# A change to a kernel

A Trainium2 kernel in raw Bass. Each change is traced through the code before it is run; then its result is given, and at the end why.

## The inputs

From the reference program:

~~~python
D_MODEL = 1024
BATCH = 1
SEQ = 1024
DEPTH = 1
DEC_BATCH = 1
DEC_SEQ = 64
PAST_LEN = 128
CHUNK = 64
SB_HEADS = 8
SB_HEAD_DIM = 128
SB_WIDTH = SB_HEADS * SB_HEAD_DIM
Q_BLOCK = 128
HG_HEADS = 8
HG_KEY_DIM = 128
HG_VAL_DIM = 128
HG_KEY_WIDTH = HG_HEADS * HG_KEY_DIM
HG_VAL_WIDTH = HG_HEADS * HG_VAL_DIM
HG_BLOCK = CHUNK // 4
LB_FLOOR = 1e-30
N_EXPERTS = 64
TOP_K = 8
N_GROUPS = 8
TOPK_GROUPS = 4
D_EXPERT = 256
D_SHARED = 256
ROUTE_SCALE = 2.5
EXPERT_BLOCK = 128
NEG_BIG = -1e9
ALPHA = (2 * DEPTH) ** 0.25
BETA = (8 * DEPTH) ** -0.25
LN_EPS = 1e-5
RMS_EPS = 1e-6
IN_SPLITS = (SB_WIDTH, SB_WIDTH, SB_WIDTH, HG_KEY_WIDTH, HG_KEY_WIDTH, HG_VAL_WIDTH, HG_VAL_WIDTH, D_MODEL, D_MODEL)
IN_WIDTH = sum(IN_SPLITS)
kernel_name = "stickbreak_hgrn2_moe_deepnorm_stream"
F32 = jnp.float32
_drawn_inputs = setup_inputs
def setup_inputs(seed: int = 0) -> dict:
    key = jax.random.key(seed)
    ks = jax.random.split(key, 24)
    def nrm(k, shape, scale):
        return jax.random.normal(k, shape, F32) * scale
    col_scale = jnp.asarray(np.concatenate(
        [np.full((s,), BETA if i in (2, 5) else 1.0, np.float32) for i, s in enumerate(IN_SPLITS)]))
    return {
        "x_prompt": nrm(ks[0], (BATCH, SEQ, D_MODEL), 1.0),
        "x_sample": nrm(ks[1], (DEC_BATCH, DEC_SEQ, D_MODEL), 1.0),
        "cache_sb_k": nrm(ks[2], (DEPTH, DEC_BATCH, PAST_LEN, SB_HEADS, SB_HEAD_DIM), 1.0),
        "cache_sb_v": nrm(ks[3], (DEPTH, DEC_BATCH, PAST_LEN, SB_HEADS, SB_HEAD_DIM), BETA),
        "state_hgrn": nrm(ks[4], (DEPTH, DEC_BATCH, HG_HEADS, HG_KEY_DIM, HG_VAL_DIM), 0.5),
        "ln_in_g": 1.0 + nrm(ks[5], (D_MODEL,), 0.02),
        "ln_in_b": nrm(ks[6], (D_MODEL,), 0.02),
        "w_in": nrm(ks[7], (DEPTH, D_MODEL, IN_WIDTH), D_MODEL ** -0.5) * col_scale,
        "w_out": nrm(ks[8], (DEPTH, SB_WIDTH, D_MODEL), SB_WIDTH ** -0.5 * BETA),
        "hg_norm": 1.0 + nrm(ks[9], (DEPTH, HG_VAL_DIM), 0.02),
        "hg_lb_logits": nrm(ks[10], (DEPTH, HG_KEY_WIDTH), 0.1),
        "ln1_g": 1.0 + nrm(ks[11], (DEPTH, D_MODEL), 0.02),
        "ln1_b": nrm(ks[12], (DEPTH, D_MODEL), 0.02),
        "w_router": nrm(ks[13], (DEPTH, D_MODEL, N_EXPERTS), D_MODEL ** -0.5),
        "router_bias": nrm(ks[14], (DEPTH, N_EXPERTS), 0.01),
        "w_exp_gate": nrm(ks[15], (DEPTH, N_EXPERTS, D_MODEL, D_EXPERT), D_MODEL ** -0.5),
        "w_exp_up": nrm(ks[16], (DEPTH, N_EXPERTS, D_MODEL, D_EXPERT), D_MODEL ** -0.5),
        "w_exp_down": nrm(ks[17], (DEPTH, N_EXPERTS, D_EXPERT, D_MODEL), D_EXPERT ** -0.5 * BETA),
        "w_sh_gate": nrm(ks[18], (DEPTH, D_MODEL, D_SHARED), D_MODEL ** -0.5),
        "w_sh_up": nrm(ks[19], (DEPTH, D_MODEL, D_SHARED), D_MODEL ** -0.5),
        "w_sh_down": nrm(ks[20], (DEPTH, D_SHARED, D_MODEL), D_SHARED ** -0.5 * BETA),
        "ln2_g": 1.0 + nrm(ks[21], (DEPTH, D_MODEL), 0.02),
        "ln2_b": nrm(ks[22], (DEPTH, D_MODEL), 0.02),
    }
def setup_inputs(seed=0):
    import zlib
    import numpy as np
    out = dict(_drawn_inputs(seed))
    spreads = {}
    factors = {'cache_sb_k': 3.578, 'state_hgrn': 8.0, 'hg_norm': 3.02, 'ln2_g': 2.749, 'ln2_b': 2.828}
    for name, (base, spread) in spreads.items():
        noise = np.random.default_rng([zlib.crc32(name.encode()), seed]).standard_normal(out[name].shape)
        drawn = base * np.exp(spread * noise) if base else spread * noise
        out[name] = __import__('jax').numpy.asarray(drawn.astype(out[name].dtype))
    for name, factor in factors.items():
        out[name] = (out[name] * factor).astype(out[name].dtype)
    return out
~~~

## The kernel

This version passes the check below. Parts that the changes do not touch are left out, as marked.

~~~python
from contextlib import ExitStack
import concourse.bass as bass
import numpy as np
from concourse import mybir
F32 = mybir.dt.float32
I32 = mybir.dt.int32
U32 = mybir.dt.uint32
F32R = mybir.dt.float32r
ACT = mybir.ActivationFunctionType
ALU = mybir.AluOpType
AX = mybir.AxisListType
P = 128
D = 1024
KT = D // P
SEQ, DEC, PAST = 1024, 64, 128
T = SEQ + DEC
NT = (T + P - 1) // P
# ... lines 18 to 24 left out
LN_EPS, RMS_EPS = 1e-5, 1e-6
# ... lines 26 to 41 left out
LEVELS = [1, 2, 4, 8, 16, 32, 64]
NL = len(LEVELS)
CHUNKS = [(0, 368), (368, 368), (736, 352)]
(C_SQ, C_SK, C_SV, C_HQ, C_HF, C_HI, C_HG, C_GS, C_GH) = range(0, 9 * D, D)
def rows(t):
    return P if t < NT - 1 else T - P * (NT - 1)
# ... lines 48 to 78 left out
def split_low(dve, lo, x, hi):
    return dve.tensor_tensor(lo, x, hi.bitcast(F32), ALU.subtract)
# ... lines 81 to 93 left out
def build(nc, a, o):
    ctx = ExitStack()
    with ctx:
        def sb(name, shape, dt=F32):
            return ctx.enter_context(nc.sbuf_tensor(name, shape, dt))
# ... lines 99 to 106 left out
        st = sb("st", [P, 2, 20])
        before = sb("before", [P, P])
# ... lines 109 to 118 left out
        def first_experts(stack, suffix):
            return [stack.enter_context(nc.sbuf_tensor(n + suffix, shape, dt)) for n, shape, dt in (
# ... lines 121 to 127 left out
        def msb(name, shape, dt=F32):
            return mix_ctx.enter_context(nc.sbuf_tensor(name, shape, dt))
# ... lines 130 to 165 left out
class Weights:
    def __init__(self, nc, name):
        self.nc, self.name = nc, name
    def __enter__(self):
        self.stack = ExitStack()
        self.raw = self.stack.enter_context(self.nc.sbuf_tensor(self.name + "_raw", [P, 2, KT, P], F32))
        self.high, self.low = (self.stack.enter_context(self.nc.sbuf_tensor(self.name + n, [P, 2, KT, P], F32R))
# ... lines 173 to 190 left out
class MixerSteps:
    def __init__(self):
        self.list, self.groups, self.last, self.at = [], [], [], {}
# ... lines 194 to 216 left out
        self.count, done = [], [0, 0]
        for n, (kind, _, _) in enumerate(self.list):
            e = 0 if kind == "N" else n % 2
            done[e] += 1
            self.count.append((e, done[e]))
# ... lines 222 to 225 left out
    def add(self, entries):
        lo = len(self.list)
        for kind, h, i in entries:
            if kind in COLUMNS and i == 0:
                self.groups.append((kind, h))
                self.last.append(None)
            if kind in COLUMNS:
                self.last[self.groups.index((kind, h))] = len(self.list) + 1
# ... lines 234 to 243 left out
def mixer(nc, a, o, xn_d, st, xT, woh, wol, ps, ident, ones, before, trir, cap, masks, lbc, small, mT_d):
    S = MixerSteps()
    UN = attention_units()
    NU = len(UN)
    LEAD = 3
    NG = len(S.groups)
# ... lines 250 to 254 left out
    with ExitStack() as c:
        def sb(name, shape, dt=F32):
            return c.enter_context(nc.sbuf_tensor(name, shape, dt))
        w = c.enter_context(Weights(nc, "w_mix"))
        qT, kT, rT, bT, kh, tmp, lsa, hg, gh, gs, oT, osbT = (
            sb(n + "_m", [P, T]) for n in "qT kT rT bT kh tmp lsa hg gh gs oT osbT".split())
        hq = sb("hq_m", [P, 2, T])
        rs = hg
        vrow, krow, vi = (sb(n + "_m", [P, NT, P]) for n in "vrow krow vi".split())
        st_ = sb("states_m", [P, 4, P])
        aT, ke = sb("aT_m", [P, 2, P]), sb("ke_m", [P, 2, P])
        ckr, ckT, cv = (sb(n + "_m", [P, P]) for n in "ckr ckT cv".split())
        eb = sb("eb_m", [P, NT])
        with ExitStack() as attention_only:
            z, l = (attention_only.enter_context(nc.sbuf_tensor(n + "_m", [P, b, 512], F32)) for n, b in (("z", 5), ("l", 3)))
            sph, spl = (attention_only.enter_context(nc.sbuf_tensor(n + "_m", [P, 3, 512], F32R)) for n in ("sph", "spl"))
        with ExitStack() as entry_only:
# ... lines 272 to 290 stand in the diff
            x_in, x_out = (xr0, xr1, xr2, xr3), (xs0, xs1, xs2, xs3)
            CONSTANTS = 3 + 3 * NL + 2
            def turned_tile(part, t, b):
                m = rows(t)
                return (part[:, 4 * b:4 * b + 4, t * P:t * P + m],
                        ps[:, 2 * (t % 2) + b, :].rearrange("p (k n) -> p k n", k=4)[:, :, 0:m])
            PA, PD = 7, 5 + NT
            staged = [w.raw[:, 0, :, :].rearrange("p k n -> p (k n)"), w.raw[:, 1, :, :].rearrange("p k n -> p (k n)"),
                      qT[:, 0:D], kT[:, 0:D], rT[:, 0:D], hq[:, HEADS % 2, 0:D],
# ... lines 300 to 305 stand in the diff
                    return rowbuf[:DEC, NT - 1, :] if i == 2 else rowbuf[:, 4 * i:4 * i + 4, :]
                if kind == "X":
                    return ckT[:, :]
                c0, cw = CHUNKS[i]
                if kind == "hq":
                    return hq[:, h % 2, c0:c0 + cw]
# ... lines 312 to 320 left out
            def room_for(eng, kind, h, seen):
# ... lines 322 to 328 left out
                if kind in ("hg", "gh"):
                    eng.wait_ge(merged, h)
# ... lines 331 to 333 left out
            def _(sp):
                def load(g):
                    kind, h = S.groups[g]
                    if g >= 2:
                        sp.wait_ge(split, g - 1)
                    c0 = COLUMNS[kind] + h * P
                    sp.dma_start(w.raw[:, g % 2, :, :], a["w_in"][0].rearrange("(k p) n -> p k n", p=P)[:, :, c0:c0 + P]) \
                        .then_inc(arrived[g % 2], 16)
# ... lines 342 to 344 left out
                def states_out(h):
                    sp.wait_ge(s_done, NT * (h + 1))
                    sp.dma_start(o[4][0, 0, h, :, :], st_[:, 0, :]).then_inc(s_out, 16)
                    sp.dma_start(o[7][0, 0, h, :, :], st_[:, 3, :]).then_inc(s_out, 16)
                def state_in(h):
                    if h:
                        sp.wait_ge(y_done, NT * h)
                        sp.wait_ge(s_done, NT * h)
                    sp.dma_start(st_[:, 2, :], a["state_hgrn"][0, 0, h, :, :]).then_inc(s_in, 16)
                def cache_keys_in(h):
                    if h:
                        sp.wait_ge(mm_done, S.at["X", h - 1, 0] + 1)
# ... lines 357 to 361 left out
                def merged_out(h):
                    sp.wait_ge(merged, h + 1 if h < HEADS - 1 else HEADS - 1 + len(CHUNKS))
                    sp.dma_start(mT_d[:, h, :], gs[:, :]).then_inc(m_out, 16)
                def x_load(t):
                    m = rows(t)
                    if t >= 4:
                        sp.wait_ge(x_out[t % 4], 16 * (t // 4))
                        sp.wait_ge(turned, t - 3)
                    src = a["x_prompt"][0, t * P:t * P + m, :] if t < NT - 1 else a["x_sample"][0, :, :]
                    sp.dma_start(xr[:m, t % 4, :], src).then_inc(x_in[t % 4], 16)
                def x_store(t):
                    m = rows(t)
                    sp.wait_ge(xn_ready, t + 1)
                    sp.dma_start(xn_d[t * P:t * P + m, :], xr[:m, t % 4, :]).then_inc(x_out[t % 4], 16)
                x_load(0)
                x_load(1)
                sp.dma_start(g_in[:, :], a["ln_in_g"].partition_broadcast(P)).then_inc(par_in, 16)
                sp.dma_start(b_in[:, :], a["ln_in_b"].partition_broadcast(P)).then_inc(par_in, 16)
# ... lines 380 to 393 left out
                for g in range(2, NG):
# ... lines 395 to 425 left out
            def _(pe):
# ... lines 427 to 459 left out
                def attention(h):
                    u0 = NU * h
                    def scores(n):
                        bank, j, qa, wd, c0, dg, first, last = UN[n]
# ... lines 464 to 602 left out
            def _(act):
# ... lines 604 to 641 left out
                def attention(h):
# ... lines 643 to 646 left out
                    def front(n):
# ... lines 648 to 655 left out
                        act.activation(lt, lt, ACT.Exp, scale=-1.0).then_inc(e_done, 1)
                        act.wait_ge(e_done, u + 1)
                        act.activation(lt, lt, ACT.Ln, bias=1.0).then_inc(l_done, 1)
# ... lines 659 to 668 left out
                    for n in range(NU + 1):
# ... lines 670 to 676 left out
                        if n == 2:
                            S.wait_evacuated(act, read, "hf", h)
                            if h:
                                act.wait_ge(silu_done, 2 * h + 1)
                            turn(1, tmp[:, :], bT[:, :], ACT.Abs)
                            turn(2, tmp[:, :], tmp[:, :], ACT.Exp, scale=-1.0)
                            turn(3, tmp[:, :], tmp[:, :], ACT.Ln, bias=1.0)
                        if n == 5:
# ... lines 685 to 687 left out
                            turn(4, tmp[:, :], bT[:, :], ACT.Abs, bias=lbc[:, 2, h:h + 1])
                            turn(5, tmp[:, :], tmp[:, :], ACT.Exp, scale=-1.0)
                            turn(6, tmp[:, :], tmp[:, :], ACT.Ln, bias=1.0)
                        if n == 6 and h:
                            roots(h - 1)
                        if n == 8:
                            act.wait_ge(pd, PD * h + 3)
                            turn(7, kh[:, :], kh[:, :], ACT.Exp, bias=lbc[:, 3, h:h + 1])
                def hgrn(h):
# ... lines 697 to 707 left out
                    def keys_out(cn):
                        j, m = NT * h + cn, rows(cn)
                        act.wait_ge(ke_done, j + 1)
                        if j >= 2:
                            act.wait_ge(su_done, j - 1)
                        act.activation(ke[:m, j % 2, :], ps[:m, KE, 0:P], ACT.Copy).then_inc(ke_copied, 1)
# ... lines 714 to 723 left out
                    for cn in range(NT):
# ... lines 725 to 737 left out
                            sigmoid(gs[:, :], gs[:, :])
                            log_set()
                        if cn in (3, 7, 8):
                            b, width = cn // 4 * 512 if cn < 8 else SEQ, DEC if cn == 8 else 512
                            act.wait_ge(y_done, NT * h + cn + 1)
                            act.activation(oT[:, b:b + width], ps[:, OH, 0:width], ACT.Copy).then_inc(oT_copied, 1)
                def high(t):
# ... lines 745 to 759 stand in the diff
                high(NT - 1)
                log_set()
                act.wait_ge(lb_dve, 1)
                act.activation(lbc[:, 2, :], lbc[:, 1, :], ACT.Exp).then_inc(lb_act, 1)
                evacuate(2, 6)
                act.wait_ge(lb_dve, 5)
                act.activation(lbc[:, 2, :], lbc[:, 0, :], ACT.Ln, scale=2.0 ** LN_SHIFT).then_inc(lb_act, 1)
# ... lines 767 to 775 left out
                act.wait_ge(oT_copied, 3 * HEADS)
                act.wait_ge(g_done, 2 * HEADS)
                for i, (c0, cw) in enumerate(CHUNKS):
                    act.activation(rs[:, c0:c0 + cw], oT[:, c0:c0 + cw], ACT.Square).then_inc(squares, 1)
                for i, (c0, cw) in enumerate(CHUNKS):
                    evacuate(S.tail[0] + i, S.tail[0] + i + 1)
                    act.wait_ge(act_read, S.count[S.tail[0] + i][1])
                    act.activation(rs[:, c0:c0 + cw], rs[:, c0:c0 + cw], ACT.Exp, scale=-0.5).then_inc(root_ready, 1)
                act.wait_ge(wo_in, 16 * HEADS)
                act.wait_ge(mm_done, projected)
                for k in range(EARLY, HEADS):
                    act.wait_ge(wo_high, k)
                    split_high(act, woh[:, k, :], staged[k]).then_inc(wo_high, 1)
            @block.vector
            def _(dve):
                seen = set()
                def evacuate(lo, hi):
                    for n in range(lo, hi):
# ... lines 794 to 796 left out
                        dve.wait_ge(mm_done, n + 1)
# ... lines 798 to 802 left out
                def silu_queries(h):
                    dve.wait_ge(sg_done, max(4 * h - 2, 1))
                    dve.tensor_tensor(hq[:, h % 2, :], hq[:, h % 2, :], lsa[:, :], ALU.mult).then_inc(silu_done, 1)
                def silu_gate(h):
                    dve.wait_ge(sg_done, min(4 * h + 3, 4 * HEADS - 2))
                    dve.tensor_tensor(hg[:, :], hg[:, :], tmp[:, :], ALU.mult).then_inc(silu_done, 1)
                def last_gates():
                    dve.wait_ge(silu_done, 2 * HEADS)
                    dve.wait_ge(sg_done, 4 * HEADS)
                    dve.tensor_tensor(gs[:, :], gs[:, :], osbT[:, :], ALU.mult).then_inc(g_done, 1)
                    dve.tensor_tensor(gh[:, :], gh[:, :], hg[:, :], ALU.mult).then_inc(g_done, 1)
                def last_merge():
                    h = HEADS - 1
                    dve.wait_ge(g_done, 2 * HEADS)
                    for i, (c0, cw) in enumerate(CHUNKS):
                        part = slice(c0, c0 + cw)
                        dve.wait_ge(oT_copied, 3 * HEADS)
                        dve.scalar_tensor_tensor(out=gh[:, part], in0=gh[:, part], scalar=hn, in1=oT[:, part], op0=ALU.mult,
                                                 op1=ALU.mult).then_inc(u_raw, 1)
                    for i, (c0, cw) in enumerate(CHUNKS):
                        part = slice(c0, c0 + cw)
                        dve.wait_ge(root_ready, h + 1 + i)
                        dve.wait_ge(u_raw, 3 * h + 1 + i)
                        dve.tensor_tensor(gh[:, part], gh[:, part], rs[:, part], ALU.mult).then_inc(last_s, 1)
                        dve.wait_ge(last_s, i + 1)
                        dve.tensor_tensor(gs[:, part], gs[:, part], gh[:, part], ALU.add).then_inc(merged, 1)
                def attention(h):
# ... lines 830 to 833 left out
                    def front(n):
# ... lines 835 to 837 left out
                        if n == 0 and h:
                            dve.wait_ge(y_done, NT * h)
# ... lines 840 to 842 left out
                    def middle(n):
# ... lines 844 to 849 left out
                        if UN[n][5]:
                            mm.then_inc(sp_raw, 1)
                            dve.wait_ge(sp_raw, len(diag) * h + diag.index(n) + 1)
# ... lines 853 to 881 left out
                    for n in range(NU + 1):
# ... lines 883 to 891 left out
                        if n == 3:
                            dve.wait_ge(pa, PA * h + 3)
                            turn(1, dve.scalar_tensor_tensor(out=lsa[:, :], in0=A, scalar=0.0, in1=tmp[:, :], op0=ALU.min,
                                                             op1=ALU.subtract))
                        if n == 4:
                            turn(2, dve.tensor_tensor(kh[:, :], lsa[:, :], A, ALU.subtract))
# ... lines 898 to 909 left out
                def hgrn(h):
                    def seg(ap, w_, hw, side):
                        return ap[:, 0:w_].rearrange("p (g u) -> p g u", u=2 * hw)[:, :, side * hw:side * hw + hw]
                    def diffs(p):
# ... lines 914 to 922 left out
                        for i in SLOT_LEVELS[p]:
                            hw = LEVELS[i]
                            mid = b.rearrange("p (g u) -> p g u", u=2 * hw)[:, :, hw - 1:hw].to_broadcast([P, cw // (2 * hw), hw])
                            for side in range(2):
                                bs, xs = seg(b, cw, hw, side), seg(x[:, e0, i, :], cw, hw, side)
                                dve.tensor_tensor(xs, *((mid, bs) if side == 0 else (bs, mid)), ALU.subtract).then_inc(diff_done, 1)
                        u = min(P, cw)
                        bs = b.rearrange("p (g u) -> p g u", u=u)
                        dve.tensor_tensor(x[:, e0, NL, 0:cw].rearrange("p (g u) -> p g u", u=u),
                                          bs[:, :, u - 1:u].to_broadcast([P, cw // u, u]), bs, ALU.subtract).then_inc(diff_done, 1)
                    def scores(cn):
                        j, m = NT * h + cn, rows(cn)
                        s = NL + 1 if m == P else NL
# ... lines 936 to 941 left out
                        if j >= 2:
                            dve.wait_ge(y_done, j - 1)
                        dve.tensor_reduce(aT[:m, j % 2, 0:m], pm[:m, j % 2, 0:s, 0:m].rearrange("p l t -> p t l"), AX.X,
                                          ALU.add).then_inc(a_done, 1)
                    def state(cn):
                        j = NT * h + cn
                        dve.wait_ge(su_done, j + 1)
                        if j:
                            dve.wait_ge(y_done, j)
                            dve.wait_ge(s_done, j)
                        if cn == 0:
                            if h:
                                dve.wait_ge(s_out, 32 * h)
                            dve.tensor_copy(st_[:, 1, :], ps[:, SU, 0:P]).then_inc(s_done, 1)
# ... lines 956 to 961 left out
                        dve.scalar_tensor_tensor(out=st_[:, dst, :], in0=st_[:, src, :], scalar=eb[:, cn:cn + 1], in1=ps[:, SU, 0:P],
                                                 op0=ALU.mult, op1=ALU.add).then_inc(s_done, 1)
# ... lines 964 to 969 left out
                    for cn in range(NT):
# ... lines 971 to 975 left out
                        if cn == 6:
                            if h + 1 < HEADS:
                                silu_queries(h + 1)
                            silu_gate(h)
                        if cn == 7 and h == HEADS - 1:
                            last_gates()
# ... lines 982 to 1026 stand in the diff
                dve.wait_ge(lb_in, 16)
                lg = lbc[:, 0, :]
                lb(dve.tensor_tensor(lbc[:, 1, :], lg, lg, ALU.subtract))
                evacuate(2, 6)
                dve.wait_ge(lb_act, 1)
                lb(dve.reciprocal(lbc[:, 0, :], lbc[:, 2, :]))
                lb(dve.tensor_tensor(lbc[:, 0, :], lbc[:, 0, :], lbc[:, 2, :], ALU.mult))
                lb(dve.tensor_tensor(lbc[:, 0, :], lbc[:, 0, :], lbc[:, 0, :], ALU.subtract))
# ... lines 1035 to 1044 left out
                for h in range(HEADS):
                    attention(h)
                    hgrn(h)
                last_merge()
                for k in range(EARLY, HEADS):
                    dve.wait_ge(wo_high, k + 1)
                    split_low(dve, wol[:, k, :], staged[k], woh[:, k, :]).then_inc(wo_low, 1)
# ... lines 1052 to 1063 stand in the diff
                        else:
                            pool.wait_ge(high_ready, g - base + 1)
                        split_low(pool, w.low[:, g % 2, :, :], w.raw[:, g % 2, :, :], w.high[:, g % 2, :, :]).then_inc(split, 1)
                        g += 1
                def merge(h, i):
                    if i == 0:
                        pool.wait_ge(oT_copied, 3 * (h + 1))
                        pool.wait_ge(g_done, 2 * (h + 1))
                        if h == 0:
                            pool.wait_ge(hn_in, 16)
                        pool.tensor_scalar(gh[:, :], gh[:, :], hn, None, ALU.mult).then_inc(u_raw, 1)
                        pool.wait_ge(u_raw, 3 * h + 1)
                        pool.tensor_tensor(gh[:, :], gh[:, :], oT[:, :], ALU.mult).then_inc(u_raw, 1)
                    if i == 1:
                        pool.wait_ge(root_ready, h + 1)
                        pool.wait_ge(u_raw, 3 * h + 2)
                        pool.tensor_tensor(gh[:, :], gh[:, :], rs[:, :], ALU.mult).then_inc(u_raw, 1)
                    if i == 2:
                        pool.wait_ge(u_raw, 3 * h + 3)
                        pool.tensor_tensor(gs[:, :], gs[:, :], gh[:, :], ALU.add).then_inc(merged, 1)
                def attention(h):
                    u0 = NU * h
                    for n in range(NU):
                        split_due(S.attn[h][max(n - LEAD + 1, 0)][0])
# ... lines 1088 to 1094 left out
                        high, low = sph[:kr, s, 0:wd], spl[:kr, s, 0:wd]
                        pool.tensor_copy(high, l[:kr, s, 0:wd]).then_inc(hi_done, 1)
                        pool.wait_ge(hi_done, u + 1)
                        split_low(pool, low, l[:kr, s, 0:wd], high).then_inc(lo_done, 1)
                        if h and n in (3, 10, 11):
                            merge(h - 1, (3, 10, 11).index(n))
                def hgrn(h):
                    def times(p):
# ... lines 1103 to 1114 left out
                        pool.tensor_tensor(x[:, e0, NL, 0:cw], x[:, e0, NL, 0:cw], kh[:, c0:c0 + cw], ALU.mult).then_inc(x_done, 1)
                    pool.wait_ge(pa, PA * (h + 1))
                    pool.wait_ge(silu_done, 2 * h + 1)
                    times(0)
                    split_due(S.hgrn[h][0][0])
# ... lines 1120 to 1122 left out
                    for cn in range(NT):
                        split_due(S.hgrn[h][cn + 1][0])
                        if cn % 2 == 0 and cn // 2 + 2 < len(PARTS):
                            times(cn // 2 + 2)
                        if cn == 6 and h == HEADS - 1:
                            pool.wait_ge(wo_in, 16 * HEADS)
                            pool.wait_ge(mm_done, projected)
                            for k in range(EARLY):
                                pool.tensor_copy(woh[:, k, :], staged[k]).then_inc(wo_high, 1)
                                pool.wait_ge(wo_high, k + 1)
                                split_low(pool, wol[:, k, :], staged[k], woh[:, k, :]).then_inc(wo_low, 1)
                        if cn == 7:
                            if h == HEADS - 1:
                                break
                            pool.wait_ge(silu_done, 2 * h + 3)
                            pool.wait_ge(sg_done, 4 * h + 5)
                            pool.tensor_tensor(gh[:, :], gh[:, :], hg[:, :], ALU.mult).then_inc(g_done, 1)
                            pool.wait_ge(osb_copied, 3 * (h + 1))
                            pool.tensor_tensor(gs[:, :], gs[:, :], osbT[:, :], ALU.mult).then_inc(g_done, 1)
                def shift(t):
# ... lines 1143 to 1149 stand in the diff
                    nonlocal n
                    pool.affine_select(out=ap, in_=ap, compare_op=ALU.is_ge, fill=0.0, base=at, pattern=pattern,
                                       channel_multiplier=cm).then_inc(built, 1)
                    n += 1
                    pool.wait_ge(built, n)
                def level(i):
                    hw = LEVELS[i]
                    v = masks[:, i + 1, :].rearrange("p (g u) -> p g u", u=2 * hw)
# ... lines 1158 to 1174 stand in the diff
                for i in range(*S.pre):
                    split_due(i)
                for h in range(HEADS):
                    attention(h)
                    hgrn(h)
SHARED_SEMAPHORES = "kept yo0 yo1 xi0 xi1 stored0 stored1 y_left y_right x_clear tab_s"
BRIDGE_SEMAPHORES = ("r_in par_in m_in0 m_in1 x_in0 x_in1 m_high m_low mm_done sum_done dve_s var_ready root_ready scaled y_ready t_done h_copied "
                     "r_done s_done chosen_done routed pos_done slot_read dest_done sent filled w_in g_done u_done sl_done h_done d_done pooled "
# ... lines 1183 to 1185 left out
def bridge(nc, block, both, sems, a, ps, ident, ones, before, st, woh, wol, mT_d, xn_d, h2_d, ys_d, tok_d, plan_d, gates_d, only_d, dest_d,
# ... lines 1187 to 1189 left out
    with ExitStack() as c:
        def sb(name, shape, dt=F32):
            return c.enter_context(nc.sbuf_tensor(name, shape, dt))
        mT = sb("mTo", [P, 2, HEADS, P])
        mh, ml = (sb(n, [P, 2, HEADS, P], F32R) for n in ("mTh", "mTl"))
        gcol, bcol = sb("gcol1", [P, D]), sb("bcol1", [P, D])
        y = sb("y1", [P, 2, D])
        xT = sb("h2T", [P, KT, T])
        wr, rb = sb("wr", [P, KT, NE]), sb("rb", [P, NE])
        wg, wu, wd = sb("swg", [P, KT, FE]), sb("swu", [P, KT, FE]), sb("swd", [P, 2, D])
        hT, sl, ys = sb("shT", [P, 2, T]), sb("ssl", [P, 2, 368]), sb("ys", [P, 2, D])
# ... lines 1201 to 1208 left out
        only = sb("only", [P, NE])
# ... lines 1210 to 1229 left out
        (r_in, par_in, m_in0, m_in1, x_in0, x_in1, m_high, m_low, mm_done, sum_done, dve_s, var_ready, root_ready,
         scaled, y_ready, t_done, h_copied, r_done, s_done, chosen_done, routed, pos_done, slot_read, dest_done, sent,
         filled, w_in, g_done, u_done, sl_done, h_done, d_done, pooled, cnt_done, ranked, ordered, planned, early_in,
         tb_in, tb_f, tbT_done) = sems
        x_in, m_in, stored, y_out = (x_in0, x_in1), (m_in0, m_in1), (stored0, stored1), (yo0, yo1)
# ... lines 1235 to 1237 left out
        def _(sp):
# ... lines 1239 to 1243 left out
            def x_load(t):
# ... lines 1245 to 1248 left out
                sp.dma_start(y[:m, t % 2, :], xn_d[t * P:t * P + m, :]).then_inc(x_in[t % 2], 16)
# ... lines 1250 to 1253 left out
            sp.dma_start(gcol[:, :], a["ln1_g"][0].partition_broadcast(P)).then_inc(par_in, 16)
            sp.dma_start(bcol[:, :], a["ln1_b"][0].partition_broadcast(P)).then_inc(par_in, 16)
# ... lines 1256 to 1269 left out
            sp.wait_ge(mm_done, 2 * NT)
# ... lines 1271 to 1415 left out
        def _(dve):
            ch = Chain(dve, dve_s)
            def sums(t):
                m = rows(t)
                stt = st[:m, t % 2, :]
# ... lines 1421 to 1430 left out
            def scale(t):
                m = rows(t)
                yt, stt = y[:m, t % 2, :], st[:m, t % 2, :]
                dve.wait_ge(root_ready, t + 1)
                ch(dve.reciprocal(stt[:, 16:17], stt[:, 15:16]))
                ch(dve.tensor_scalar(yt, yt, stt[:, 12:13], stt[:, 16:17], ALU.subtract, ALU.mult))
                if t == 0:
                    dve.wait_ge(par_in, 32)
                dve.tensor_tensor(yt, yt, gcol[:m, :], ALU.mult).then_inc(scaled, 1)
# ... lines 1440 to 1592 left out
        def _(act):
# ... lines 1594 to 1624 left out
            def high(t):
# ... lines 1626 to 1668 left out
        def _(pool):
            def low(t):
# ... lines 1671 to 1724 left out
def experts(nc, block, both, sems, a, ps, ident, h2_d, ys_d, order, tab, tabw, tabq, bufs):
# ... lines 1726 to 1736 left out
    with ExitStack() as c:
        def sb(name, shape, dt=F32):
            return c.enter_context(nc.sbuf_tensor(name, shape, dt))
# ... lines 1740 to 1747 left out
        gcol, bcol, xr = sb("gcol2", [P, D]), sb("bcol2", [P, D]), sb("xr2", [P, NT, D])
# ... lines 1749 to 1752 left out
        y_out, x_in = (yo0, yo1), (xi0, xi1)
        g_in, u_in, d_in, stored = (gi0, gi1), (ui0, ui1), (di0, di1), (st0, st1)
        high, low = (gh, uh, dh), (gl, ul, dl)
# ... lines 1756 to 1759 left out
        def high_part(act, which, e):
            arrived, raw, hi = ((g_in, wg, wgh), (u_in, wu, wuh), (d_in, wd, wdh))[which]
# ... lines 1762 to 1766 left out
        def low_part(dve, which, e):
            raw, hi, lo = ((wg, wgh, wgl), (wu, wuh, wul), (wd, wdh, wdl))[which]
# ... lines 1769 to 1787 left out
        def _(sp):
            names = ("w_exp_gate", "w_exp_up", "w_exp_down")
            def load(which, e):
                arrived, raw = ((g_in, wg), (u_in, wu), (d_in, wd))[which]
# ... lines 1792 to 1927 left out
        def _(act):
# ... lines 1929 to 1940 left out
            def copy_rows(e):
# ... lines 1942 to 1944 left out
                for n in range(2 * tiles[e]):
# ... lines 1946 to 1951 left out
                    act.activation(yo[:m, b, j, q * 512:(q + 1) * 512], ps[part, DB[n], :], ACT.Copy,
                                   scale=wcol[part, b, j:j + 1]).then_inc(y_ready, 1)
# ... lines 1954 to 2047 left out
def late_slots(nc, tok_d, dest_d, picks_d, pairs_d, step_d, limit_d):
    with ExitStack() as c:
        def sb(name, shape, dt=F32):
            return c.enter_context(nc.sbuf_tensor(name, shape, dt))
# ... lines 2052 to 2055 left out
        pf, df, before = (sb(n, [P, NT * TOPK]) for n in ("lpf", "ldf", "lbefore"))
# ... lines 2057 to 2106 left out
def overflow(nc, a, ps, ident, h2_d, ys_d, tok_d, plan_d, gates_d, only_d, dest_d, picks_d, pairs_d, step_d, limit_d, bufs):
    wg, wu, wd, xg, sl, yo = bufs
    with ExitStack() as c:
# ... lines 2110 to 2117 left out
        with nc.Fori(0, OVB) as i:
            with nc.If(i < total):
                with Phase(nc, "oin ocl ox ot ocp ogu os oh od osc oy oout", ("ox", "oout")) as (block, (
# ... lines 2121 to 2149 left out
                    def _(pe):
                        pe.wait_ge(ox, 48)
                        turned = xg[:, 0, 0, :].rearrange("r (p k) -> r k p", k=KT)
# ... lines 2153 to 2189 left out
def combine(nc, o, ys_d, gcol, bcol, xr):
    with ExitStack() as c:
        ys = c.enter_context(nc.sbuf_tensor("ysr", [P, NT, D], F32))
        total, mean, spread, root, inverse = (c.enter_context(nc.sbuf_tensor(n, [P, NT], F32))
# ... lines 2194 to 2196 left out
        with Phase(nc, "x_in0 x_in1 x_in2 x_in3 x_in4 x_in5 x_in6 x_in7 x_in8 eps_set summed centre spread_ready root_ready inverted "
# ... lines 2198 to 2200 left out
            x_in = (x_in0, x_in1, x_in2, x_in3, x_in4, x_in5, x_in6, x_in7, x_in8)
# ... lines 2202 to 2213 left out
            def _(dve):
                def add(t):
                    m = rows(t)
                    dve.wait_ge(x_in[t], 16)
                    dve.scalar_tensor_tensor(out=ys[:m, t, :], in0=xr[:m, t, :], scalar=ALPHA, in1=ys[:m, t, :], op0=ALU.mult, op1=ALU.add,
                                             accum_out=total[:m, t:t + 1]).then_inc(summed, 1)
# ... lines 2220 to 2270 left out
~~~

## The check

Each version is built for the chip and then run in the instruction-level simulator with its race detector on. The run must end, and the outputs must be finite and agree with the reference within bounds. A version can fail by a data race, a semaphore race, a deadlock, NaN or inf, wrong values, a read of memory that it has not written, or a refusal by the build. The simulator fills memory that was never written with NaN and refuses most reads of bytes that still belong to an earlier tile. The race detector takes semaphore waits and drains, with what follows from them, as order. Queue order serves between TensorE's matmuls and transposes, except in the row-tile case below; on another engine it does not order a compute instruction's write after an earlier compute instruction's read, whatever the distance. It also counts as data races, when nothing orders them, two engines on one PSUM bank and 32-partition quadrant, reads included; two matmuls from different row tiles of one tiling mode into one bank and quadrant; and two Pool instructions in which different Q7 cores both read or both write the same 16 partitions, the cores being counted from each operand's start partition. A wait on an engine's compute instruction covers its earlier compute instructions. Most reads of SBUF or PSUM bytes last written under another tensor's name are refused, padding included.

## Change 1, to the kernel above

~~~diff
--- before.py
+++ after.py
@@ -272,19 +272,20 @@
             xr = entry_only.enter_context(nc.sbuf_tensor("xr_m", [P, 4, D], F32))
             g_in, b_in = (entry_only.enter_context(nc.sbuf_tensor(n + "_m", [P, D], F32)) for n in ("g_in", "b_in"))
             tri = entry_only.enter_context(nc.sbuf_tensor("tri", [P, 2, P], F32))
+            ste = entry_only.enter_context(nc.sbuf_tensor("ste", [P, NT, 20], F32))
         x, pm = sb("x_m", [P, 2, NL + 1, 256]), sb("pm_m", [P, 2, NL + 1, P])
         qe = sb("qe_m", [P, T])
         epsc, hn = small[:, 0:1], small[:, 1:2]
         with Phase(nc, "arrived0 arrived1 rounded split mm_done act_read dve_read hn_in ck_in cv_in s_in v_out k_out s_out m_out "
                        "z_done abs_done e_done l_done z_copied sp_raw sp_done hi_done lo_done c_done arg_raw arg_done w_done o_done "
                        "osb_copied pa pd diff_done exp_done eb_done qe_exp qe_done x_done p_done masked a_done ke_done ke_copied "
-                       "y_done oT_copied su_done s_done sg_done silu_done g_done squares root_ready u_raw merged wo_in wo_high wo_low last_s par_in xr0 xr1 xr2 xr3 var_ready rstd_ready entry_s shift_ready normed scaled xn_ready turned x_high x_low xs0 xs1 xs2 xs3 "
+                       "y_done oT_copied su_done s_done sg_done silu_done g_done squares root_ready u_raw merged wo_in wo_high wo_low last_s par_in xr0 xr1 xr2 xr3 var_ready rstd_ready entry_s inverse_ready entry_sum entry_mean entry_square scaled normed xn_ready turned x_high x_low xs0 xs1 xs2 xs3 "
                        "memo built lb_in lb_act lb_dve high_ready") as (block, (
                 arrived0, arrived1, rounded, split, mm_done, act_read, dve_read, hn_in, ck_in, cv_in, s_in, v_out, k_out, s_out, m_out,
                 z_done, abs_done, e_done, l_done, z_copied, sp_raw, sp_done, hi_done, lo_done, c_done, arg_raw, arg_done, w_done, o_done,
                 osb_copied, pa, pd, diff_done, exp_done, eb_done, qe_exp, qe_done, x_done, p_done, masked, a_done, ke_done, ke_copied,
                 y_done, oT_copied, su_done, s_done, sg_done, silu_done, g_done, squares, root_ready, u_raw, merged, wo_in, wo_high, wo_low, last_s,
-                par_in, xr0, xr1, xr2, xr3, var_ready, rstd_ready, entry_s, shift_ready, normed, scaled, xn_ready, turned, x_high, x_low,
+                par_in, xr0, xr1, xr2, xr3, var_ready, rstd_ready, entry_s, inverse_ready, entry_sum, entry_mean, entry_square, scaled, normed, xn_ready, turned, x_high, x_low,
                 xs0, xs1, xs2, xs3, memo, built, lb_in, lb_act, lb_dve, high_ready)):
             read = (act_read, dve_read)
             arrived = (arrived0, arrived1)
@@ -300,6 +301,9 @@
                       vrow[:, 0:KT, :].rearrange("p t c -> p (t c)"), krow[:, 0:KT, :].rearrange("p t c -> p (t c)")]
             projected = S.last[-1]
             EARLY = 4
+            BY_SCALAR = (1, 3, 5, 7)
+            by_vector = [t for t in range(NT) if t not in BY_SCALAR]
+            entry_dump = x[:, 0, 0:4, :].rearrange("p a c -> p (a c)")
             def destination(kind, h, i):
                 if kind in ("V", "I", "K"):
                     rowbuf = {"V": vrow, "I": vi, "K": krow}[kind]
@@ -745,15 +749,44 @@
                     act.wait_ge(turned, t + 1)
                     for b in range(2):
                         split_high(act, *turned_tile(xT[0], t, b)).then_inc(x_high, 1)
+                def entry_total(t):
+                    m = rows(t)
+                    act.wait_ge(x_in[t % 4], 16 * (t // 4 + 1))
+                    act.activation(entry_dump[:m, :], xr[:m, t % 4, :], ACT.Copy, accum_out=ste[:m, t, 14:15]).then_inc(entry_sum, 1)
+                def entry_spread(t):
+                    m, n = rows(t), BY_SCALAR.index(t) + 1
+                    stt = ste[:m, t, :]
+                    act.wait_ge(entry_sum, n)
+                    act.activation(stt[:, 12:13], stt[:, 14:15], ACT.Copy, scale=1.0 / D).then_inc(entry_mean, 1)
+                    act.wait_ge(entry_mean, n)
+                    act.activation(entry_dump[:m, :], xr[:m, t % 4, :], ACT.Square, scale=-1.0, bias=stt[:, 12:13],
+                                   accum_out=stt[:, 13:14]).then_inc(entry_square, 1)
+                def entry_root(t):
+                    stt = ste[:rows(t), t, :]
+                    if t in BY_SCALAR:
+                        act.wait_ge(entry_square, BY_SCALAR.index(t) + 1)
+                        act.activation(stt[:, 15:16], stt[:, 13:14], ACT.Sqrt, scale=1.0 / D, bias=stt[:, 18:19]).then_inc(rstd_ready, 1)
+                    else:
+                        act.wait_ge(var_ready, by_vector.index(t) + 1)
+                        act.activation(stt[:, 15:16], stt[:, 13:14], ACT.Sqrt, bias=stt[:, 18:19]).then_inc(rstd_ready, 1)
+                def entry_scale(t):
+                    m = rows(t)
+                    act.wait_ge(scaled, t + 1)
+                    act.wait_ge(inverse_ready, t + 1)
+                    act.activation(xr[:m, t % 4, :], xr[:m, t % 4, :], ACT.Copy, scale=ste[:m, t, 16:17]).then_inc(normed, 1)
+                act.wait_ge(memo, 4)
+                entry_total(1)
+                entry_root(0)
+                entry_spread(1)
                 for t in range(NT):
-                    m = rows(t)
-                    stt = st[:m, t % 2, :]
-                    act.wait_ge(var_ready, t + 1)
-                    act.activation(stt[:, 15:16], stt[:, 14:15], ACT.Sqrt).then_inc(rstd_ready, 1)
+                    if t + 1 < NT:
+                        if t and t + 1 in BY_SCALAR:
+                            entry_total(t + 1)
+                            entry_spread(t + 1)
+                        entry_root(t + 1)
+                    entry_scale(t)
                     if t >= 2:
                         high(t - 2)
-                    act.wait_ge(shift_ready, t + 1)
-                    act.activation(xr[:m, t % 4, :], xr[:m, t % 4, :], ACT.Identity, scale=stt[:, 16:17], bias=stt[:, 17:18]).then_inc(normed, 1)
                     if t in (7, 8):
                         evacuate(t - 7, t - 6)
                 high(NT - 2)
@@ -982,45 +1015,43 @@
                         state(cn)
                 def statistics(t):
                     m = rows(t)
-                    xt, stt = xr[:m, t % 4, :], st[:m, t % 2, :]
+                    xt, stt = xr[:m, t % 4, :], ste[:m, t, :]
                     dve.wait_ge(x_in[t % 4], 16 * (t // 4 + 1))
-                    if t >= 2:
-                        dve.wait_ge(normed, t - 1)
                     for b in range(2):
                         ch(dve.bn_stats(stt[:, 6 * b:6 * b + 6], xt[:, 512 * b:512 * b + 512]))
-                    ch(dve.bn_aggr(stt[:, 12:14], stt[:, 0:12]))
-                    dve.tensor_scalar(stt[:, 14:15], stt[:, 13:14], LN_EPS, None, ALU.add).then_inc(var_ready, 1)
-                def scale(t):
-                    stt = st[:rows(t), t % 2, :]
-                    dve.wait_ge(rstd_ready, t + 1)
-                    ch(dve.reciprocal(stt[:, 16:17], stt[:, 15:16]))
-                    dve.scalar_tensor_tensor(out=stt[:, 17:18], in0=stt[:, 12:13], scalar=-1.0, in1=stt[:, 16:17], op0=ALU.mult,
-                                             op1=ALU.mult).then_inc(shift_ready, 1)
-                def gain(t):
+                    dve.bn_aggr(stt[:, 12:14], stt[:, 0:12]).then_inc(var_ready, 1)
+                def centre(t):
                     m = rows(t)
+                    stt = ste[:m, t, :]
                     if t == 0:
                         dve.wait_ge(par_in, 32)
-                    dve.wait_ge(normed, t + 1)
-                    dve.tensor_tensor(xr[:m, t % 4, :], xr[:m, t % 4, :], g_in[:m, :], ALU.mult).then_inc(scaled, 1)
+                    if t in BY_SCALAR:
+                        dve.wait_ge(entry_square, BY_SCALAR.index(t) + 1)
+                    else:
+                        dve.wait_ge(var_ready, by_vector.index(t) + 1)
+                    dve.scalar_tensor_tensor(out=xr[:m, t % 4, :], in0=xr[:m, t % 4, :], scalar=stt[:, 12:13], in1=g_in[:m, :],
+                                             op0=ALU.subtract, op1=ALU.mult).then_inc(scaled, 1)
+                    dve.wait_ge(rstd_ready, t + 1)
+                    dve.reciprocal(stt[:, 16:17], stt[:, 15:16]).then_inc(inverse_ready, 1)
                 def low(t):
                     for b in range(2):
                         dve.wait_ge(x_high, 2 * t + b + 1)
                         dst, src = turned_tile(xT[1], t, b)
                         split_low(dve, dst, src, turned_tile(xT[0], t, b)[0]).then_inc(x_low, 1)
                 ch = Chain(dve, entry_s)
+                dve.memset(ste[:, :, 18:19], LN_EPS).then_inc(memo, 1)
                 dve.memset(tri[:, :, :], 1.0).then_inc(memo, 1)
                 dve.memset(masks[:, :, :], 1.0).then_inc(memo, 1)
                 dve.memset(small[:, 0:1], RMS_EPS).then_inc(memo, 1)
+                statistics(0)
                 for t in range(NT):
-                    statistics(t)
-                    if t >= 1:
-                        gain(t - 1)
-                    scale(t)
+                    centre(t)
+                    if t + 2 in by_vector:
+                        statistics(t + 2)
                     if t >= 2:
                         low(t - 2)
                     if t in (7, 8):
                         evacuate(t - 7, t - 6)
-                gain(NT - 1)
                 low(NT - 2)
                 low(NT - 1)
                 lb = Chain(dve, lb_dve)
@@ -1052,12 +1083,18 @@
             @block.gpsimd
             def _(pool):
                 g = 0
+                def split_first():
+                    nonlocal g
+                    pool.wait_ge(arrived[g], 16)
+                    pool.tensor_copy(w.high[:, g, :, :], w.raw[:, g, :, :]).then_inc(rounded, 1)
+                    pool.wait_ge(rounded, g + 1)
+                    split_low(pool, w.low[:, g, :, :], w.raw[:, g, :, :], w.high[:, g, :, :]).then_inc(split, 1)
+                    g += 1
                 def split_due(done):
                     nonlocal g
-                    while g < NG and (g < 2 or S.last[g - 2] <= done):
+                    while g < NG and S.last[g - 2] <= done:
                         pool.wait_ge(arrived[g % 2], 16 * (g // 2 + 1))
-                        if g >= 2:
-                            pool.wait_ge(mm_done, S.last[g - 2])
+                        pool.wait_ge(mm_done, S.last[g - 2])
                         if g < base:
                             pool.tensor_copy(w.high[:, g % 2, :, :], w.raw[:, g % 2, :, :]).then_inc(rounded, 1)
                             pool.wait_ge(rounded, g + 1)
@@ -1143,7 +1180,7 @@
                     m = rows(t)
                     if t == 0:
                         pool.wait_ge(par_in, 32)
-                    pool.wait_ge(scaled, t + 1)
+                    pool.wait_ge(normed, t + 1)
                     pool.tensor_tensor(xr[:m, t % 4, :], xr[:m, t % 4, :], b_in[:m, :], ALU.add).then_inc(xn_ready, 1)
                 n = 0
                 def keep(ap, at, pattern, cm):
@@ -1158,17 +1195,19 @@
                     keep(v, 0, [[-2 * hw, P // (2 * hw)], [0, 2 * hw]], 1)
                     keep(v, hw - 1, [[2 * hw, P // (2 * hw)], [0, 2 * hw]], -1)
                     keep(v, -hw, [[0, P // (2 * hw)], [1, 2 * hw]], 0)
-                pool.wait_ge(memo, 3)
+                pool.wait_ge(memo, 4)
                 keep(tri[:, 0, :], 0, [[-1, P]], 1)
                 keep(tri[:, 1, :], -1, [[1, P]], -1)
                 pool.tensor_copy(trir[:, :, :], tri[:, :, :]).then_inc(built, 1)
                 n += 1
                 for t in range(NT):
                     shift(t)
-                    if t == 0:
-                        split_due(0)
-                    if 1 <= t < 8:
-                        level(t - 1)
+                    if t in (0, 2):
+                        split_first()
+                    if t >= 5:
+                        level(t - 5)
+                for i in range(4, NL):
+                    level(i)
                 keep(masks[:, 0, :], 0, [[1, P]], -1)
                 keep(masks[:, 0, :], 0, [[-1, P]], 1)
                 assert n == CONSTANTS
~~~

### Trace

1. The diff in order.
- A new buffer `ste` [P, NT, 20] joins `entry_only`; the phase renames its semaphores (`inverse_ready`, `entry_sum`, `entry_mean`, `entry_square` in, `shift_ready` out).
- `BY_SCALAR`, `by_vector` and `entry_dump = x[:, 0, 0:4, :]` are new.
- ScalarE takes the sums of tiles 1, 3, 5, 7 into `ste` columns 12 to 14, the roots into 15, and a scale of `xr` in place.
- VectorE: `statistics` writes `ste`, `centre` replaces `gain` and part of `scale`, and a memset fills `ste` column 18. `statistics` runs two tiles ahead.
- Pool: `split_first` serves groups 0 and 1, `split_due` loses its `g < 2` case, `shift` waits on `normed`, `memo` is awaited at 4, and the levels move to t = 5 and later.

2. Do the `memo` counts agree? VectorE increments it for `ste`, `tri`, `masks` and `small`, four in all. ScalarE and Pool both wait for 4, so `ste[:, :, 18:19]` is written before the first `Sqrt` takes it as bias. Closed.

3. Do the constants still add up? `keep` runs twice for `tri`, then comes one copy. Levels 0 to 3 run at t = 5, 6, 7, 8 and levels 4 to 6 after, 7 × 3 = 21 calls, then two more. The sum is 26, and `CONSTANTS` = 3 + 21 + 2 = 26.

4. Does Pool's split survive? At t = 0, g = 0 waits `arrived[0]` at 16, `rounded` at 1, and increments `split` to 1. At t = 2, g = 1 waits `arrived[1]` at 16, `rounded` at 2, and `split` reaches 2. Then `split_due` starts with g = 2 and reads `S.last[0]`. `load(2)` waits for `split` 1, so the raw slot is free. `base` stands in left-out lines.

5. Do the statistics counts match? VectorE runs `statistics(0)`, then 2, 4, 6, 8 after `centre(0)`, 2, 4, 6, so `var_ready` runs 1 to 5 with `by_vector.index(t) + 1`. ScalarE's odd tiles give `entry_square` 1 to 4. Roots go out as 0, 1, 2 and so on to 8, so `rstd_ready` t + 1 names tile t. At t = 8 no further root is asked for.

6. Can the look-ahead deadlock? At VectorE t = 4, `statistics(6)` needs `x_load(6)`, thus `turned` 3. Turning tile 2 can need `low(0)` and `high(0)`, both issued at t = 2. At t = 6, `statistics(8)` needs `turned` 5, thus at most `low(2)` from t = 4. ScalarE's `entry_total(7)` at t = 6 needs `turned` 4, thus `high(1)` from t = 3. The printed waits leave no cycle; the rest of SP's order is left out.

7. Is the arithmetic right? ScalarE computes `Square(mean - x)`, sums it, and takes `Sqrt(sum / D + eps)`. `centre` forms (x - mean) · g, `entry_scale` multiplies by the reciprocal root, and `shift` adds `b_in`. This is the same layer norm. The `[P, 1]` scale and bias operands are forms the Trainium skill's ScalarE page allows.

8. Where does `entry_dump` lie? `xr_m`, `g_in_m`, `b_in_m`, `tri` and `ste` are entered on `entry_only` inside `with ExitStack() as entry_only:`. The line `x, pm = sb("x_m", [P, 2, NL + 1, 256]), ...` stands one indent further left, so it is allocated after that stack has been closed and its bytes released. The attention buffers end before it in the same manner. These scopes overlay one region: attention 28672 bytes, entry 16384 + 4096 + 4096 + 1024 + 720 = 26320 bytes, then `x_m` 16384, `pm_m` 8192 and `qe_m` 4352 bytes. `xr_m` is the first of its scope and `x_m` the first after it, each 16384 bytes per partition, so `x_m` starts where `xr_m` starts.

9. Which bytes does the dump hit? `x[:, 0, 0:4, :]` is 4 × 256 × 4 = 4096 bytes from the start of `x_m`. `xr[:, 0, :]` is 1024 × 4 = 4096 bytes from the start of `xr_m`. They are the same bytes, the slot of tiles 0, 4 and 8. The name `x` looks idle during entry, but its memory is not.

10. Does a wait order the first dump write? `entry_total(1)` waits for `memo` 4 and `x_in[1]` 16, then writes all 4096 bytes. Slot 0 is filled by `x_load(0)`, which increments `x_in[0]`; ScalarE has not waited on it. `memo` is incremented before `statistics(0)`, so it orders neither that DMA nor VectorE's `bn_stats` of `xr[:, 0, :]`.

11. Do later trips repeat it? `entry_root(0)` waits for `var_ready` 1, so `entry_spread(1)` follows the `bn_stats` of tile 0, yet its dump write still has no order against `centre(0)`, which reads and writes slot 0 after `var_ready` 1 and `par_in` 32. At t = 2, `entry_total(3)` writes slot 0 with no wait on `x_out[0]`, while `x_store(0)` or `x_load(4)` may use it.

12. What else does the overlap cause? `centre(0)` reads bytes under `xr_m` that were last written under `x_m` whenever the dump comes first, which would be refused, and the values would be sums of wrong data. That refusal needs a later read; the unordered write of `entry_total(1)` against `bn_stats` stands before it on any schedule.

13. Weighing: counts, constants and the pipeline close. The overlap of `entry_dump` with slot 0 of `xr` is decisive. The forecast is a data race at ScalarE's first dump write, with the refused read under another name as the nearest alternative.

Verdict before the run: it fails with a data race (chance of passing: 5 in 100).

### Result

The version failed with a data race.

~~~text
RaceCondition: Single-core race (core 0)
WRITE(x_m) without proper synchronization with prior op READ(xr_m) which is DVE instruction #5, but this WRITE is only synchronized with DVE instructions through #4.
Prior Instruction I-11518 : DVE BNStats wait:S[xr0]>=16 out=[dt.float32@ste_set:[[180, 128], [1, 6]]] in=[dt.float32@xr_m_set:[[4096, 128], [1, 512]]]  update:S[entry_s]++1
Current Instruction I-9053 : ACT Activation wait:S[xr1]>=16 out=[dt.float32@x_m_set:[[4096, 128], [1, 1024]], dt.float32@ste_set+34:[[180, 128], [1, 1]]] in=[dt.float32@xr_m_set+1024:[[4096, 128], [1, 1024]], 0, 1, 0] func=ActivationFunctionType.Copy  update:S[entry_sum]++1
~~~

## Trying a fix

Steps 8 to 10 found this fault: `I-9053`, `entry_total(1)`, writes 1024 columns at the start of `x_m`, over the slot of `xr_m` that `I-11518`, `statistics(0)`, reads as DVE instruction 5. ACT's order reaches only DVE instruction 4. The dump needs bytes idle throughout entry.

~~~diff
--- before.py
+++ after.py
@@ -304,5 +304,5 @@
             BY_SCALAR = (1, 3, 5, 7)
             by_vector = [t for t in range(NT) if t not in BY_SCALAR]
-            entry_dump = x[:, 0, 0:4, :].rearrange("p a c -> p (a c)")
+            entry_dump = oT[:, 0:D]
             def destination(kind, h, i):
                 if kind in ("V", "I", "K"):
~~~

`oT` is allocated before the overlaid scopes and holds 1088 columns, so 1024 fit without new space. Its first printed use is ScalarE's copy after `y_done`, which rewrites every column before a merge reads it. `entry_square` orders successive dumps and is awaited in `entry_root(7)` before that copy. The remaining risk is a left-out use of `oT` or a second fault in the new pipeline that this race hid; the printed counts close. Chance of passing: 84 in 100.

The patched version passed the check.

The run bears out the cause and the move: the dump no longer touches `xr`, and the new pipeline's waits hold in the simulator; the patched version was not run on a chip. The try credits `entry_square` alone with ordering the dumps: within one tile it is `entry_sum`, awaited in `entry_spread`, that orders the second dump after the first, and `entry_square`, awaited in `entry_root`, orders the next tile's dump. The patch cures the fault with no added wait and gives up no part of the change. `osbT`, also `[P, T]`, would likely serve too, but its writers stand in left-out lines.

## Why change 1 failed

The deciding rule, that a semaphore wait or drain must order a write after another engine's read, comes from the check's description; the overlay comes from the code. What protected these lines before the change is that no printed entry step wrote `x`.

A chip would be harmed too: the Trainium skill's architecture page calls unsynchronized access by independent engines a real hazard, and the dump can replace tile 0 before VectorE reads it (not run).

The trace in hindsight. The forecast was right, and steps 8 to 10 decided it. Step 10 names the reported pair as well as the DMA into slot 0, which the message does not mention. Step 6 rests in part on left-out TensorE and SP lines, and step 4 leaves `base` unread; the patched version's pass bears both out in the simulator, along with the counts of steps 2, 3 and 5. The refused read of step 12 and the later trips of step 11 have no run behind them, and the patched version has neither, since its dump leaves `xr` alone.

To carry over. When a change sends an unwanted output into a buffer that looks idle, find that buffer's allocation scope and work out which other scopes' bytes it shares, then list the waits between the dump write and every read and write of those bytes, DMAs included.
